# A change to a kernel

A Trainium2 kernel in Tile for eight cores. Each change is traced through the code before it is run; then its result is given, and at the end why.

## The inputs

From the reference program:

~~~python
D_MODEL = 2048
BATCH = 1
SEQ = 256
DEPTH = 2
MIX_WIDTH = D_MODEL
HEAD_DIM = 128
Q_BLOCK = 128
SB_WIDTH = MIX_WIDTH // 2
SB_HEADS = SB_WIDTH // HEAD_DIM
SC_WIDTH = MIX_WIDTH - SB_WIDTH
SC_GROUPS = SC_WIDTH // HEAD_DIM
CONV_WIDTH = 3
CHUNK = 128
SG_WIDTH = MIX_WIDTH // 2
SG_GROUP_DIM = 128
SG_GROUPS = SG_WIDTH // SG_GROUP_DIM
FOX_WIDTH = MIX_WIDTH - SG_WIDTH
FOX_HEADS = FOX_WIDTH // HEAD_DIM
IN_AB = 3 * SB_WIDTH + 3 * SC_WIDTH
IN_CD = 2 * SG_WIDTH + 3 * FOX_WIDTH + FOX_HEADS
D_FF = 5632
EPS = 1e-6
kernel_name = "hybrid_stickbreak_shortconv_chunkgmlp_fox_block"
_drawn_inputs = setup_float32
def setup_float32(seed: int = 0) -> dict:
    key = jax.random.key(0)
    ks = iter(jax.random.split(key, 32))
    f32 = jnp.float32
    def w(shape, fan_in):
        return jax.random.normal(next(ks), shape, f32) * (fan_in ** -0.5)
    def gain(n):
        return 1.0 + 0.02 * jax.random.normal(next(ks), (n,), f32)
    inp = {}
    inp["x"] = jax.random.normal(next(ks), (BATCH, SEQ, D_MODEL), f32)
    inp["l0_mix_norm_g"] = gain(D_MODEL)
    inp["l0_w_in"] = w((D_MODEL, IN_AB), D_MODEL)
    inp["l0_sc_conv_w"] = w((CONV_WIDTH, SC_WIDTH), CONV_WIDTH)
    inp["l0_w_out"] = w((MIX_WIDTH, D_MODEL), MIX_WIDTH)
    inp["l0_ffn_norm_g"] = gain(D_MODEL)
    inp["l0_ffn_up"] = w((D_MODEL, 2 * D_FF), D_MODEL)
    inp["l0_ffn_conv_w"] = w((CONV_WIDTH, 2 * D_FF), CONV_WIDTH)
    inp["l0_ffn_down"] = w((D_FF, D_MODEL), D_FF)
    inp["l1_mix_norm_g"] = gain(D_MODEL)
    inp["l1_w_in"] = w((D_MODEL, IN_CD), D_MODEL)
    inp["l1_fox_b_f"] = 1.0 + 0.5 * jax.random.normal(next(ks), (FOX_HEADS,), f32)
    inp["l1_sg_w"] = w((SG_GROUPS, CHUNK, CHUNK), CHUNK)
    inp["l1_sg_b"] = 1.0 + 0.1 * jax.random.normal(next(ks), (SG_GROUPS, CHUNK), f32)
    inp["l1_sg_norm_g"] = gain(SG_WIDTH)
    inp["l1_w_out"] = w((MIX_WIDTH, D_MODEL), MIX_WIDTH)
    inp["l1_ffn_norm_g"] = gain(D_MODEL)
    inp["l1_ffn_up"] = w((D_MODEL, 2 * D_FF), D_MODEL)
    inp["l1_ffn_conv_w"] = w((CONV_WIDTH, 2 * D_FF), CONV_WIDTH)
    inp["l1_ffn_down"] = w((D_FF, D_MODEL), D_FF)
    inp["final_norm_g"] = gain(D_MODEL)
    return inp
def setup_float32(seed=0):
    import zlib
    import numpy as np
    out = dict(_drawn_inputs(seed))
    spreads = {}
    factors = {'l0_ffn_norm_g': 4.036,
     'l1_mix_norm_g': 4.796,
     'l1_sg_norm_g': 72.167,
     'l1_ffn_norm_g': 23.494,
     'final_norm_g': 23.655,
     'l1_sg_b': 2.948,
     'l1_fox_b_f': 2.993}
    for name, (base, spread) in spreads.items():
        noise = np.random.default_rng([zlib.crc32(name.encode()), seed]).standard_normal(out[name].shape)
        drawn = base * np.exp(spread * noise) if base else spread * noise
        out[name] = __import__('jax').numpy.asarray(drawn.astype(out[name].dtype))
    for name, factor in factors.items():
        out[name] = (out[name] * factor).astype(out[name].dtype)
    return out
def setup_inputs():
    return {k: jnp.asarray(v).astype(jnp.bfloat16) for k, v in setup_float32(0).items()}
~~~

## The kernel

This version passes the check below.

~~~python
from collections import deque
import concourse.bass as bass
from concourse import mybir
BF = mybir.dt.bfloat16
F32 = mybir.dt.float32
ALU = mybir.AluOpType
ACTF = mybir.ActivationFunctionType
AX = mybir.AxisListType
RG = [list(range(8))]
CORES = ("core_a", "core_b", "hbm")
P = 128
D = 2048
EPS = 1e-6
SCALE = 128 ** -0.5
NEG = -1e30
TAB_LOG = "natural_log_exp_and_others"
TAB_GELU = "gelu_apprx_tanh_and_others"
def input_shard_spec():
    return {
        "l0_w_out": (None, CORES),
        "l0_ffn_norm_g": (CORES,),
        "l0_ffn_down": (CORES, None),
        "l1_mix_norm_g": (CORES,),
        "l1_fox_b_f": (CORES,),
        "l1_sg_w": (CORES, None, None),
        "l1_sg_b": (CORES, None),
        "l1_sg_norm_g": (CORES,),
        "l1_w_out": (None, CORES),
        "l1_ffn_norm_g": (CORES,),
        "l1_ffn_down": (CORES, None),
        "final_norm_g": (CORES,),
    }
def kernel(tc, ins, outs):
    nc = tc.nc
    from contextlib import ExitStack
    with ExitStack() as es:
        _body(tc, nc, ins, outs, es)
def _body(tc, nc, ins, outs, es):
    const = es.enter_context(tc.sbuf_pool(name="const", bufs=1))
    wp = es.enter_context(tc.sbuf_pool(name="wp", bufs=1))
    rp = es.enter_context(tc.sbuf_pool(name="rp", bufs=1))
    ap_ = es.enter_context(tc.sbuf_pool(name="ap", bufs=1))
    tp = es.enter_context(tc.sbuf_pool(name="tp", bufs=2))
    pp = es.enter_context(tc.psum_pool(name="pp", bufs=5))
    ps = es.enter_context(tc.psum_pool(name="ps", bufs=3))
    es.enter_context(tc.manual_schedule())
    mm = nc.tensor.matmul
    TR = nc.tensor.transpose
    V = nc.vector
    A = nc.scalar
    G = nc.gpsimd
    def bank(dt=F32):
        return pp.tile([P, 512 if dt == F32 else 1024], dt, name="bank", tag="bank")
    def sbank(dt=F32):
        return ps.tile([P, 512 if dt == F32 else 1024], dt, name="sbank", tag="sbank")
    x = ins["x"]
    prm0 = const.tile([16, P], BF, name="prm0")
    A.dma_start(out=prm0[:], in_=ins["l0_mix_norm_g"].rearrange("(k p) -> k p", p=P))
    xt = wp.tile([P, 2, D], BF, name="xt", tag="wd")
    nc.sync.dma_start(out=xt[:, 0, :], in_=x[0, 0:P, :])
    pid = nc.sync.partition_id()
    quad = pid % 4
    side = pid // 4
    queue = deque()
    hist = []
    SYNC = mybir.DependencyInfo(mybir.DependencyClass.Sync, mybir.DependencyReason.DATA)
    def pump(n, gate=None):
        for i in range(min(n, len(queue))):
            d = queue.popleft()()
            if gate is not None and i == 0:
                tc.add_manual_dep(d.ins, gate.ins.name, SYNC, reason="exchange first")
            if len(hist) >= 3:
                tc.add_manual_dep(d.ins, hist[-3].ins.name, SYNC, reason="bounded prefetch")
            hist.append(d)
    def wload(out, in_):
        queue.append(lambda: nc.sync.dma_start(out=out, in_=in_))
    win0 = []
    for b in range(3):
        t = wp.tile([P, 16, 256], BF, name=f"win0{b}", tag=f"win{b}")
        for kh in range(2):
            src = ins["l0_w_in"][kh * 1024:(kh + 1) * 1024, bass.ds(side * 3072 + quad * 256 + b * 1024, 256)]
            nc.sync.dma_start(out=t[:, 8 * kh:8 * kh + 8, :], in_=src.rearrange("(k p) n -> p k n", p=P))
        win0.append(t)
        if b == 0:
            nc.sync.dma_start(out=xt[:, 1, :], in_=x[0, P:2 * P, :])
    prm = const.tile([32, P], BF, name="prm")
    V.memset(prm[:], 0.0)
    def prow(r, n, src):
        nc.sync.dma_start(out=prm[r:r + n, :], in_=src)
    prow(19, 2, ins["l0_ffn_norm_g"].rearrange("(k p) -> k p", p=P))
    prow(21, 2, ins["l1_mix_norm_g"].rearrange("(k p) -> k p", p=P))
    prow(23, 2, ins["l1_ffn_norm_g"].rearrange("(k p) -> k p", p=P))
    prow(25, 2, ins["final_norm_g"].rearrange("(k p) -> k p", p=P))
    prow(27, 1, ins["l1_sg_norm_g"].rearrange("(k p) -> k p", p=P))
    for s in range(2):
        prow(3 * s, 3, ins["l0_sc_conv_w"][:, bass.ds(quad * 256 + s * P, P)])
    xown = ap_.tile([P, 2, 256], BF, name="xown")
    nc.sync.dma_start(out=xown[:], in_=x[0, :, bass.ds(pid * 256, 256)].rearrange("(h p) n -> p h n", p=P))
    cwsrc = []
    for l in range(2):
        t = const.tile([3, 2, 704], BF, name=f"cw{l}")
        w = ins[f"l{l}_ffn_conv_w"]
        for i in range(2):
            nc.sync.dma_start(out=t[:, i, :], in_=w[:, bass.ds(pid * 704 + i * 5632, 704)])
        cwsrc.append(t)
    wf = const.tile([P, 2, 8], BF, name="wf")
    with nc.allow_non_contiguous_dma(reason="eight forget-gate columns"):
        nc.sync.dma_start(out=wf[:], in_=ins["l1_w_in"][bass.ds(pid * 256, 256), 5120:5128].rearrange("(s p) n -> p s n", p=P))
    sgw = const.tile([P, P], BF, name="sgw")
    nc.sync.dma_start(out=sgw[:], in_=ins["l1_sg_w"][0, :, :])
    sgb = const.tile([P, P], BF, name="sgb")
    nc.sync.dma_start(out=sgb[:], in_=ins["l1_sg_b"][0, :].partition_broadcast(P))
    bfc = const.tile([P, 1], BF, name="bfc")
    nc.sync.dma_start(out=bfc[:], in_=ins["l1_fox_b_f"][:].partition_broadcast(P))
    def load_in1():
        tiles = [wp.tile([P, 16, 256], BF, name=f"win1{j}", tag=f"win{j}") for j in range(3)]
        res = {}
        for j, b in enumerate((1, 2, 3, 4, 0)):
            dst = tiles[j // 2][:, :, (j % 2) * P:(j % 2 + 1) * P]
            src = ins["l1_w_in"][:, bass.ds(pid * P + b * 1024, P)]
            for kh in range(2):
                wload(dst[:, 8 * kh:8 * kh + 8, :],
                      src[1024 * kh:1024 * (kh + 1), :].rearrange("(k p) n -> p k n", p=P))
            res[b] = dst
        return res
    def load_out(l):
        t = wp.tile([P, 16, 256], BF, name=f"wo{l}", tag="wo")
        for k in range(2):
            wload(t[:, 8 * k:8 * k + 8, :],
                  ins[f"l{l}_w_out"][1024 * k:1024 * (k + 1), :].rearrange("(k p) n -> p k n", p=P))
        return t
    def load_up(l):
        res = {}
        w = ins[f"l{l}_ffn_up"]
        for name, off, base, n in (("g1", 0, 0, 384), ("u1", 5632, 0, 384), ("g2", 0, 384, 320), ("u2", 5632, 384, 320)):
            t = wp.tile([P, 16, n], BF, name=f"up{l}{name}", tag=f"up{name}")
            for k in range(4):
                src = w[512 * k:512 * (k + 1), bass.ds(pid * 704 + off + base, n)]
                wload(t[:, 4 * k:4 * k + 4, :], src.rearrange("(k p) n -> p k n", p=P))
            res[name] = t
        res["t"] = wp.tile([P, 16, P], BF, name=f"up{l}t", tag="upt")
        return res
    def load_down(l):
        t = wp.tile([P, 6, D], BF, name=f"wd{l}", tag="wd")
        w = ins[f"l{l}_ffn_down"]
        for k in range(5):
            wload(t[:, k, :], w[k * P:(k + 1) * P, :])
        wload(t[0:64, 5, :], w[640:704, :])
        return t
    def cmask(name, init, fill, op, cm, pat, dt=F32):
        t = const.tile([P, P], dt, name=name)
        G.memset(t[:], init)
        G.affine_select(out=t[:], in_=t[:], compare_op=op, fill=fill, base=0,
                        pattern=[[pat, P]], channel_multiplier=cm)
        return t
    A.preload_act_table_set(TAB_LOG)
    identb = cmask("identb", 0.0, 1.0, ALU.not_equal, 1, -1, BF)
    identf = cmask("identf", 0.0, 1.0, ALU.not_equal, 1, -1)
    mhalf = const.tile([P, 1], F32, name="mhalf")
    V.memset(mhalf[:], -0.5)
    nones = const.tile([P, P], F32, name="nones")
    V.memset(nones[:], -1.0)
    ones1 = const.tile([P, 1], F32, name="ones1")
    V.memset(ones1[:], 1.0)
    vpid = V.partition_id()
    sel8 = const.tile([P, 2, 8], F32, name="sel8")
    V.memset(sel8[:], 0.0)
    V.memset(sel8[:, 0, 0:4], 1.0)
    V.memset(sel8[:, 1, 4:8], 1.0)
    sel = const.tile([P, 2], F32, name="sel")
    V.tensor_copy(out=sel[:].unsqueeze(2), in_=sel8[:, :, bass.ds(vpid, 1)])
    recv_mix = [rp.tile([P, 8, 256], BF, name=f"rmix{h}") for h in range(2)]
    recv_x = [rp.tile([P, 8, 256], BF, name=f"rx{h}") for h in range(2)]
    recv_y = [rp.tile([P, 8, 256], BF, name=f"ry{h}") for h in range(2)]
    recv_ss = [rp.tile([P, 8, 2], F32, name=f"rss{i}") for i in range(8)]
    recv_st = [rp.tile([P, 8, 2], F32, name=f"rst{h}") for h in range(2)]
    cc = es.enter_context(tc.collective(
        replica_groups=RG,
        shared_outs=[t[:] for t in recv_mix + recv_x + recv_y + recv_ss + recv_st],
        sems=26))
    sems = iter(cc.sems)
    negk = cmask("negk", 0.0, NEG, ALU.is_gt, -1, 1, BF)
    tinc = cmask("tinc", -1.0, 0.0, ALU.is_ge, 1, -1)
    def gather(dst, src, pat="R p f -> S p R f"):
        s = next(sems)
        inc = cc.remote_dma_broadcast_einops(dst, src, remote_sem=s, repeat=pat)
        cc.wait_inc(s, inc, acquire=[dst])
    def alltoall(dst, src):
        s = next(sems)
        inc = cc.remote_dma_broadcast_einops(dst, src, remote_sem=s, rearrange="R p S f -> S p R f")
        cc.wait_inc(s, inc, acquire=[dst])
    xres = ap_.tile([P, 2, 256], F32, name="xres")
    def rstd_col(ss_ap):
        col = tp.tile([P, 1], F32, name="rcol")
        V.tensor_scalar(out=col[:], in0=ss_ap, scalar1=1.0 / D, scalar2=EPS, op0=ALU.mult, op1=ALU.add)
        rc = tp.tile([P, 1], F32, name="rc")
        G.tensor_tensor(out=rc[:], in0=col[:], in1=mhalf[:], op=ALU.pow)
        return rc
    def rstd_row(rc):
        b = sbank()
        mm(b[:, 0:P], lhsT=rc[:, 0:1].to_broadcast([P, P]), rhs=identf[:], start=True, stop=True)
        rb = tp.tile([P, P], F32, name="rb")
        A.copy(out=rb[:], in_=b[:, 0:P])
        return rb
    def ss_total(ssg):
        s = tp.tile([P, 2], F32, name="sstot")
        V.tensor_reduce(out=s[:], in_=ssg[:].rearrange("p r o -> p o r"), axis=AX.X, op=ALU.add)
        return s
    ssi = iter(recv_ss)
    prmT = const.tile([P, 32], F32, name="prmT")
    gown = {("ffn", 0): 19, ("mix", 1): 21, ("ffn", 1): 23, ("fin", 0): 25}
    def send_x(h, key):
        pay = tp.tile([P, 2, P], BF, name="xpay")
        gi = gown[key]
        xs = xres[:, :, h * P:(h + 1) * P]
        for s in range(2):
            d = V.tensor_scalar(out=pay[:, s, :], in0=xres[:, s, h * P:(h + 1) * P],
                                scalar1=prmT[:, gi + s:gi + s + 1], scalar2=None, op0=ALU.mult)
        if key[0] != "fin":
            gather(recv_x[h][:], pay[:].rearrange("p s t -> p (s t)"))
        sq = tp.tile([P, 2, P], F32, name="sq")
        A.activation(out=sq[:], in_=xs, func=ACTF.Square)
        dst = next(ssi)
        def rest():
            if key[0] == "fin":
                b = sbank(BF)
                for s in range(2):
                    TR(b[:, s * P:(s + 1) * P], pay[:, s, :], identb[:])
                pay2 = tp.tile([P, 256], BF, name="xpay2")
                V.tensor_copy(out=pay2[:], in_=b[:, 0:256])
                gather(recv_x[h][:], pay2[:])
            b = sbank()
            for s in range(2):
                mm(b[:, 0:1], lhsT=sq[:, s, :], rhs=ones1[:], start=(s == 0), stop=(s == 1), skip_group_check=True)
            if key[0] == "mix":
                for s in range(2):
                    mm(b[:, 8:16], lhsT=pay[:, s, :], rhs=wf[:, s, :], start=False, stop=(s == 1), skip_group_check=True)
                ssp = tp.tile([P, 8, 2], F32, name="ssf")
                A.copy(out=ssp[:, :, 0], in_=b[:, 0:1].to_broadcast([P, 8]))
                e = A.copy(out=ssp[:, :, 1], in_=b[:, 8:16])
                alltoall(dst[:], ssp[:])
            else:
                ssp = tp.tile([P, 2], F32, name="ssp")
                e = A.copy(out=ssp[:], in_=b[:, 0:1].to_broadcast([P, 2]))
                gather(dst[:], ssp[:])
            return e
        return dst, rest, d
    ut = ap_.tile([P, 11, 258], F32, name="ut")
    g0 = const.tile([P, 16], F32, name="g0")
    b = sbank(BF)
    TR(b[:, 0:16], prm0[:], identb[0:16, 0:16])
    V.tensor_copy(out=g0[:], in_=b[:, 0:16])
    hT, rst0, rcs = [], [None] * 2, []
    def xpose(h):
        t = wp.tile([P, 16, P], BF, name=f"hT{h}", tag=f"hT{h}")
        for c in range(2):
            b = sbank(BF)
            for j in range(8):
                kb = c * 8 + j
                TR(b[:, j * P:(j + 1) * P], xt[:, h, kb * P:(kb + 1) * P], identb[:])
            if (h, c) == (0, 1):
                for j in range(8):
                    A.activation(out=t[:, 8 + j, :], in_=b[:, j * P:(j + 1) * P], func=ACTF.Copy, scale=g0[:, 8 + j:9 + j])
            else:
                V.tensor_tensor(out=t[:, c * 8:c * 8 + 8, :], in0=b[:].rearrange("p (k t) -> p k t", k=8),
                                in1=g0[:, c * 8:c * 8 + 8].unsqueeze(2).to_broadcast([P, 8, P]), op=ALU.mult)
        hT.append(t)
        junk = ut[:].rearrange("p a b -> p (a b)")[:, 0:D]
        ss = tp.tile([P, 1], F32, name="ss0")
        A.activation(out=junk, in_=xt[:, h, :], func=ACTF.Square, accum_out=ss[:])
        rcs.append(rstd_col(ss[:]))
    pqk = [bank(), bank()]
    pv = [bank(), bank()]
    def in0(h, blk, cb):
        dst = pqk[h][:, (2 * blk + cb) * P:(2 * blk + cb + 1) * P] if blk < 2 else pv[h][:, cb * P:(cb + 1) * P]
        for kb in range(16):
            mm(dst, lhsT=win0[blk][:, kb, cb * P:(cb + 1) * P], rhs=hT[h][:, kb, :],
               start=(kb == 0), stop=(kb == 15), skip_group_check=True)
    xpose(0)
    in0(0, 0, 0)
    in0(0, 0, 1)
    in0(0, 1, 0)
    xpose(1)
    rst0[0] = rstd_row(rcs[0])
    in0(0, 1, 1)
    in0(0, 2, 0)
    in0(0, 2, 1)
    rst0[1] = rstd_row(rcs[1])
    q0t, k0t, v0t, a0t, z0 = [None] * 2, [None] * 2, [None] * 2, [None] * 2, [None] * 2
    vTt, payA, rsq = [None] * 2, [None] * 2, [None] * 2
    cx = ap_.tile([P, 2, 2 + 256], F32, name="cx")
    V.memset(cx[:, :, 0:2], 0.0)
    scw = lambda s, j: prmT[:, 3 * s + j:3 * s + j + 1]
    bc2 = lambda t: t[:].unsqueeze(1).to_broadcast([P, 2, P])
    v3 = lambda ap: ap.rearrange("p (s t) -> p s t", t=P)
    def att_evac(h):
        rb = rst0[h]
        q0t[h] = tp.tile([P, 2, P], BF, name="q")
        V.scalar_tensor_tensor(out=q0t[h][:], in0=v3(pqk[h][:, 0:256]), scalar=SCALE, in1=bc2(rb), op0=ALU.mult, op1=ALU.mult)
        k0t[h] = ap_.tile([P, 2, P], BF, name=f"k0{h}")
        V.tensor_tensor(out=k0t[h][:], in0=v3(pqk[h][:, 256:512]), in1=bc2(rb), op=ALU.mult)
        vTt[h] = tp.tile([P, 2, P], BF, name="vT")
        V.tensor_tensor(out=vTt[h][:], in0=v3(pv[h][:, 0:256]), in1=bc2(rb), op=ALU.mult)
    def att_z(h):
        z = z0[h] = sbank()
        nb = h + 1
        first = True
        for hd in range(2):
            for kb in range(nb):
                sl = z[:, (hd * nb + kb) * P:(hd * nb + kb + 1) * P]
                mm(sl, lhsT=k0t[kb][:, hd, :], rhs=q0t[h][:, hd, :], start=first, stop=False, skip_group_check=True)
                first = False
            mm(sl, lhsT=identb[:], rhs=negk[:], start=False, stop=True, skip_group_check=True)
        b = sbank(BF)
        for hd in range(2):
            TR(b[:, hd * P:(hd + 1) * P], vTt[h][:, hd, :], identb[:])
        n = 256 * nb
        az = ap_.tile([P, 512], F32, name="az")
        A.activation(out=az[:, 0:n], in_=z[:, 0:n], func=ACTF.Abs)
        A.activation(out=az[:, 0:n], in_=az[:, 0:n], func=ACTF.Exp, scale=-1.0)
        A.activation(out=az[:, 0:n], in_=az[:, 0:n], func=ACTF.Ln, bias=1.0)
        v0t[h] = ap_.tile([P, 2, P], BF, name=f"v0{h}")
        A.copy(out=v0t[h][:], in_=v3(b[:, 0:256]))
        return az
    def att_sp(h, az):
        n = 256 * (h + 1)
        V.scalar_tensor_tensor(out=az[:, 0:n], in0=z0[h][:, 0:n], scalar=0.0, in1=az[:, 0:n], op0=ALU.max, op1=ALU.add)
    def att_cum(h, az):
        z = z0[h]
        nb = h + 1
        n = 256 * nb
        mm(z[:, 0:n], lhsT=tinc[:], rhs=az[:, 0:n], start=False, stop=True, skip_group_check=True)
        if h:
            for hd in range(2):
                mm(z[:, 2 * hd * P:(2 * hd + 1) * P], lhsT=nones[:], rhs=az[:, (2 * hd + 1) * P:(2 * hd + 2) * P],
                   start=False, stop=True, skip_group_check=True)
        a0t[h] = ap_.tile([P, 512], BF, name="a0")
        A.activation(out=a0t[h][:, 0:n], in_=z[:, 0:n], func=ACTF.Exp)
    def att_av(h):
        nb = h + 1
        o = sbank()
        for hd in range(2):
            for kb in range(nb):
                mm(o[:, hd * P:(hd + 1) * P], lhsT=v0t[kb][:, hd, :], rhs=a0t[h][:, (hd * nb + kb) * P:(hd * nb + kb + 1) * P],
                   start=(kb == 0), stop=(kb == nb - 1), skip_group_check=True)
        payA[h] = ap_.tile([P, 2, P], F32, name="payA")
        A.activation(out=payA[h][:], in_=v3(o[:, 0:256]), func=ACTF.Copy, scale=sel[:, 0:1])
    cvy = [None, None]
    def conv_in(h):
        T = h * P
        rb2 = tp.tile([P, P], F32, name="rb2")
        V.tensor_tensor(out=rb2[:], in0=rst0[h][:], in1=rst0[h][:], op=ALU.mult)
        cxs = cx[:, :, 2 + T:2 + T + P]
        V.tensor_tensor(out=cxs, in0=v3(pv[h][:, 0:256]), in1=bc2(rb2), op=ALU.mult)
        V.tensor_tensor(out=cxs, in0=v3(pqk[h][:, 256:512]), in1=cxs, op=ALU.mult)
        y = cvy[h] = tp.tile([P, 2, P], F32, name="yc")
        for s in range(2):
            A.activation(out=y[:, s, :], in_=cx[:, s, T:T + P], func=ACTF.Copy, scale=scw(s, 0))
    def conv_mid(h):
        T = h * P
        y = cvy[h]
        for s in range(2):
            for j in (1, 2):
                V.scalar_tensor_tensor(out=y[:, s, :], in0=cx[:, s, T + j:T + j + P], scalar=scw(s, j), in1=y[:, s, :], op0=ALU.mult, op1=ALU.add)
        gb = tp.tile([P, 2, P], F32, name="gb")
        V.scalar_tensor_tensor(out=gb[:], in0=v3(pqk[h][:, 0:256]), scalar=sel[:, 1:2], in1=bc2(rst0[h]), op0=ALU.mult, op1=ALU.mult)
        V.tensor_tensor(out=y[:], in0=y[:], in1=gb[:], op=ALU.mult)
    def mix_send(h):
        pay = tp.tile([P, 2, P], BF, name="mpay")
        d = V.tensor_tensor(out=pay[:], in0=cvy[h][:], in1=payA[h][:], op=ALU.add)
        gather(recv_mix[h][:], pay[:].rearrange("p s t -> p (s t)"))
        return d
    def load_params():
        b = sbank(BF)
        TR(b[:, 0:32], prm[:], identb[0:32, 0:32])
        V.tensor_copy(out=prmT[:], in_=b[:, 0:32])
        b = sbank(BF)
        for h in range(2):
            for s in range(2):
                TR(b[:, (s * 2 + h) * P:(s * 2 + h + 1) * P], xown[:, h, s * P:(s + 1) * P], identb[:])
        V.tensor_copy(out=xres[:], in_=b[:, 0:512].rearrange("p (s t) -> p s t", s=2))
    def convw(l):
        t = cwsrc[l]
        b = sbank(BF)
        for i in range(2):
            for j in range(5):
                TR(b[:, (2 * j + i) * 4:(2 * j + i) * 4 + 3], t[:, i, j * P:(j + 1) * P], identb[0:3, 0:3])
            TR(b[64 * i:64 * i + 64, 40:43], t[:, i, 640:704], identb[0:3, 0:3])
        o = const.tile([P, 44], F32, name=f"cwT{l}")
        V.tensor_copy(out=o[:].rearrange("p (i c) -> p i c", c=4)[:, :, 0:3],
                      in_=b[:, 0:44].rearrange("p (i c) -> p i c", c=4)[:, :, 0:3])
        return o
    wo0 = load_out(0)
    up0 = load_up(0)
    wdn0 = load_down(0)
    pump(6)
    att_evac(0)
    in0(1, 0, 0)
    az0 = att_z(0)
    load_params()
    in0(1, 0, 1)
    conv_in(0)
    in0(1, 1, 0)
    att_sp(0, az0)
    att_cum(0, az0)
    in0(1, 1, 1)
    att_av(0)
    conv_mid(0)
    pump(3, mix_send(0))
    in0(1, 2, 0)
    in0(1, 2, 1)
    att_evac(1)
    az1 = att_z(1)
    conv_in(1)
    cw0 = convw(0)
    cw1 = convw(1)
    att_sp(1, az1)
    def outproj(h, wo, kmap):
        b = sbank()
        for kb in range(16):
            R, s = kmap(kb)
            for cb in range(2):
                mm(b[:, cb * P:(cb + 1) * P], lhsT=wo[:, kb, cb * P:(cb + 1) * P],
                   rhs=recv_mix[h][:, R, s * P:(s + 1) * P],
                   start=(kb == 0 and cb == 0), stop=(kb == 15), skip_group_check=True)
        xs = xres[:, :, h * P:(h + 1) * P]
        V.tensor_tensor(out=xs, in0=b[:, 0:256].rearrange("p (s t) -> p s t", s=2), in1=xs, op=ALU.add)
    km0 = lambda kb: (kb // 2, kb % 2)
    km1 = lambda kb: (kb % 8, kb // 8)
    acts = []
    for h in range(2):
        t = ap_.tile([P, 6, P], BF, name=f"act{h}")
        acts.append(t)
    G.memset(acts[0][64:128, 5, :], 0.0)
    G.memset(acts[1][64:128, 5, :], 0.0)
    rbs = {}
    def up_mm(h, bk, w, cw, ssg=None, hooks={}):
        rhs = lambda kb: recv_x[h][:, kb // 2, (kb % 2) * P:(kb % 2 + 1) * P]
        def lhs(i, kb):
            if i == 10:
                return w["t"][:, kb, :]
            n = "gu"[i % 2]
            j = i // 2
            if j < 3:
                return w[n + "1"][:, kb, j * P:(j + 1) * P]
            return w[n + "2"][:, kb, (j - 3) * P:(j - 2) * P]
        blocks = list(range(4 * bk, min(4 * bk + 4, 11)))
        nb = len(blocks)
        b = bank()
        for j, i in enumerate(blocks):
            for kb in range(16):
                mm(b[:, j * P:(j + 1) * P], lhsT=lhs(i, kb), rhs=rhs(kb), start=(kb == 0), stop=(kb == 15))
            if j in hooks:
                hooks[j]()
        if bk == 0:
            rbs[h] = rstd_row(rstd_col(ss_total(ssg)[:, 0:1]))
        return [h, bk, b, blocks, cw]
    def up_ev1(st):
        h, bk, b, blocks, cw = st
        T = h * P
        nb = len(blocks)
        V.tensor_tensor(out=ut[:, 4 * bk:4 * bk + nb, 2 + T:2 + T + P],
                        in0=b[:, 0:nb * P].rearrange("p (j t) -> p j t", j=nb),
                        in1=rbs[h][:].unsqueeze(1).to_broadcast([P, nb, P]), op=ALU.mult)
        c = tp.tile([P, 4, P], F32, name="cv")
        st.append(c)
        for j, i in enumerate(blocks):
            A.activation(out=c[:, j, :], in_=ut[:, i, T:T + P], func=ACTF.Copy, scale=cw[:, 4 * i:4 * i + 1])
    def up_ev2(st):
        h, bk, b, blocks, cw, c = st
        T = h * P
        for j, i in enumerate(blocks):
            for tap in (1, 2):
                V.scalar_tensor_tensor(out=c[:, j, :], in0=ut[:, i, T + tap:T + tap + P],
                                       scalar=cw[:, 4 * i + tap:4 * i + tap + 1], in1=c[:, j, :],
                                       op0=ALU.mult, op1=ALU.add)
        sg = tp.tile([P, 2, P], F32, name="sg")
        def gate(th, g, u, out):
            A.activation(out=th, in_=g, func=ACTF.Tanh, scale=0.5)
            V.scalar_tensor_tensor(out=th, in0=th, scalar=1.0, in1=g, op0=ALU.add, op1=ALU.mult)
            V.scalar_tensor_tensor(out=out, in0=th, scalar=0.5, in1=u, op0=ALU.mult, op1=ALU.mult)
        if bk < 2:
            cv = c[:].rearrange("p (a b) t -> p a b t", b=2)
            gate(sg[:], cv[:, :, 0, :], cv[:, :, 1, :], acts[h][:, 2 * bk:2 * bk + 2, :])
        else:
            ct = tp.tile([64, P], F32, name="ct")
            A.copy(out=ct[:], in_=c[64:128, 2, :])
            gate(sg[:, 0, :], c[:, 0, :], c[:, 1, :], acts[h][:, 4, :])
            gate(sg[0:64, 1, :], c[0:64, 2, :], ct[:], acts[h][0:64, 5, :])
    def up_ev(st):
        up_ev1(st)
        up_ev2(st)
    def tail_copy(w):
        V.tensor_copy(out=w["t"][:, :, 0:64], in_=w["g2"][:, :, 256:320])
        V.tensor_copy(out=w["t"][:, :, 64:128], in_=w["u2"][:, :, 256:320])
    ysend = [wp.tile([P, 8, 256], BF, name=f"ys{h}", tag=f"hT{h}") for h in range(2)]
    def down_init():
        return {}
    def down(h, wd, units, bs):
        for bk, k0, k1 in units:
            if bk not in bs:
                bs[bk] = bank()
            b = bs[bk]
            for j in range(4):
                nb = 4 * bk + j
                for kk in range(k0, k1):
                    mm(b[:, j * P:(j + 1) * P], lhsT=wd[:, kk, nb * P:(nb + 1) * P], rhs=acts[h][:, kk, :],
                       start=(kk == 0 and j == 0), stop=(kk == 5), skip_group_check=True)
            if k1 == 6:
                dst = ysend[h][:, 2 * bk:2 * bk + 2, :]
                src = b[:].rearrange("p (r f) -> p r f", r=2)
                if bk % 2 == 0:
                    e = V.tensor_copy(out=dst, in_=src)
                else:
                    e = A.copy(out=dst, in_=src)
        return e if units[-1][2] == 6 else None
    def ysum(h):
        b = sbank()
        for r in range(8):
            mm(b[:, 0:256], lhsT=identb[:], rhs=recv_y[h][:, r, :], start=(r == 0), stop=(r == 7))
        xs = xres[:, :, h * P:(h + 1) * P]
        V.tensor_tensor(out=xs, in0=b[:, 0:256].rearrange("p (s t) -> p s t", s=2), in1=xs, op=ALU.add)
    G.memset(wdn0[64:128, 5, :], 0.0)
    G.memset(ut[:, :, 0:2], 0.0)
    negq = cmask("negq", 0.0, NEG, ALU.is_ge, 1, -1, BF)
    tgt = cmask("tgt", 1.0, 0.0, ALU.is_gt, 1, -1)
    tle = cmask("tle", -1.0, 0.0, ALU.is_ge, -1, 1)
    wmask = cmask("wmask", 1.0, 0.0, ALU.is_ge, -1, 1)
    win1 = {}
    k1, vv1, lf1 = [None, None], [None, None], [None, None]
    wsT = const.tile([P, P], BF, name="wsT")
    sgg = prmT[:, 27:28]
    m1 = [dict(), dict()]
    def wst():
        b = sbank(BF)
        TR(b[:, 0:P], sgw[:], identb[:])
        V.tensor_tensor(out=wsT[:], in0=b[:, 0:P], in1=wmask[:], op=ALU.mult)
    def in1(h, ssg, ups):
        d = m1[h]
        bv, bu, b3 = bank(), bank(), bank()
        xk = lambda kb: recv_x[h][:, kb // 2, (kb % 2) * P:(kb % 2 + 1) * P]
        def tokmajor(dst, blk):
            for kb in range(16):
                mm(dst, lhsT=xk(kb), rhs=win1[blk][:, kb, :], start=(kb == 0), stop=(kb == 15), skip_group_check=True)
        def featmajor(dst, blk):
            for kb in range(16):
                mm(dst, lhsT=win1[blk][:, kb, :], rhs=xk(kb), start=(kb == 0), stop=(kb == 15), skip_group_check=True)
        tokmajor(bv[:, 0:P], 1)
        featmajor(b3[:, 0:P], 2)
        tot = ss_total(ssg)
        rc = rstd_col(tot[:, 0:1])
        rb = rstd_row(rc)
        featmajor(b3[:, P:256], 3)
        tokmajor(b3[:, 256:384], 4)
        up_ev1(ups)
        gv = ap_.tile([P, P], F32, name=f"gv{h}")
        stt = tp.tile([P, 2], F32, name="stt")
        A.activation(out=gv[:], in_=bv[:, 0:P], func=ACTF.Gelu_apprx_tanh, scale=rc[:], accum_out=stt[:, 0:1])
        junk = tp.tile([P, P], F32, name="junk2")
        A.activation(out=junk[:], in_=gv[:], func=ACTF.Square, accum_out=stt[:, 1:2])
        gather(recv_st[h][:], stt[:])
        f = tp.tile([P, 1], F32, name="f")
        V.scalar_tensor_tensor(out=f[:], in0=tot[:, 1:2], scalar=rc[:], in1=bfc[:], op0=ALU.mult, op1=ALU.add)
        up_ev2(ups)
        A.preload_act_table_set(TAB_LOG)
        fa = tp.tile([P, 1], F32, name="fa")
        A.activation(out=fa[:], in_=f[:], func=ACTF.Abs)
        A.activation(out=fa[:], in_=fa[:], func=ACTF.Exp, scale=-1.0)
        A.activation(out=fa[:], in_=fa[:], func=ACTF.Ln, bias=1.0)
        q = tp.tile([P, P], BF, name="q1")
        V.scalar_tensor_tensor(out=q[:], in0=b3[:, 0:P], scalar=SCALE, in1=rb[:], op0=ALU.mult, op1=ALU.mult)
        k = ap_.tile([P, P], BF, name=f"k1{h}")
        V.tensor_tensor(out=k[:], in0=b3[:, P:256], in1=rb[:], op=ALU.mult)
        lf = ap_.tile([P, 1], F32, name=f"lf{h}")
        V.scalar_tensor_tensor(out=lf[:], in0=f[:], scalar=0.0, in1=fa[:], op0=ALU.min, op1=ALU.subtract)
        vv = ap_.tile([P, P], BF, name=f"vv{h}")
        V.tensor_scalar(out=vv[:], in0=b3[:, 256:384], scalar1=rc[:], scalar2=None, op0=ALU.mult)
        k1[h], lf1[h], vv1[h] = k, lf, vv
        featmajor(bu[:, 0:P], 0)
        lg = sbank()
        for kb in range(h + 1):
            mm(lg[:, kb * P:(kb + 1) * P], lhsT=q[:], rhs=k1[kb][:], start=(kb == 0), stop=False, skip_group_check=True)
        mm(lg[:, h * P:(h + 1) * P], lhsT=identb[:], rhs=negq[:], start=False, stop=False, skip_group_check=True)
        for kb in range(h + 1):
            mm(lg[:, kb * P:(kb + 1) * P], lhsT=lf1[kb][:, 0:1].to_broadcast([P, P]), rhs=(tgt if kb == 0 else tle)[:],
               start=False, stop=True, skip_group_check=True)
        n = (h + 1) * P
        nmx = tp.tile([P, 1], F32, name="nmx")
        V.tensor_reduce(out=nmx[:], in_=lg[:, 0:n], axis=AX.X, op=ALU.max, negate=True)
        p = tp.tile([P, 256], F32, name="pexp")
        sm = tp.tile([P, 1], F32, name="sm")
        A.activation(out=p[:, 0:n], in_=lg[:, 0:n], func=ACTF.Exp, bias=nmx[:], accum_out=sm[:])
        A.preload_act_table_set(TAB_GELU)
        tot2 = tp.tile([P, 2], F32, name="tot")
        V.tensor_reduce(out=tot2[:], in_=recv_st[h][:].rearrange("p r s -> p s r"), axis=AX.X, op=ALU.add)
        V.tensor_scalar(out=tot2[:], in0=tot2[:], scalar1=1.0 / 1024, scalar2=None, op0=ALU.mult)
        var = tp.tile([P, 1], F32, name="var")
        V.tensor_tensor(out=var[:], in0=tot2[:, 0:1], in1=tot2[:, 0:1], op=ALU.mult)
        V.tensor_tensor(out=var[:], in0=tot2[:, 1:2], in1=var[:], op=ALU.subtract)
        V.tensor_scalar(out=var[:], in0=var[:], scalar1=0.0, scalar2=EPS, op0=ALU.max, op1=ALU.add)
        G.tensor_tensor(out=var[:], in0=var[:], in1=mhalf[:], op=ALU.pow)
        us = tp.tile([P, P], F32, name="us")
        V.tensor_tensor(out=us[:], in0=bu[:, 0:P], in1=rb[:], op=ALU.mult)
        gu = ap_.tile([P, P], BF, name=f"gu{h}")
        A.activation(out=gu[:], in_=us[:], func=ACTF.Gelu_apprx_tanh)
        V.reciprocal(out=sm[:], in_=sm[:])
        pb_ = tp.tile([P, 256], BF, name="pb")
        V.tensor_scalar(out=pb_[:, 0:n], in0=p[:, 0:n], scalar1=sm[:], scalar2=None, op0=ALU.mult)
        d["vn"] = vn = tp.tile([P, P], BF, name="vn")
        V.tensor_scalar(out=vn[:], in0=gv[:], scalar1=tot2[:, 0:1], scalar2=var[:], op0=ALU.subtract, op1=ALU.mult)
        d.update(pb=pb_, gu=gu)
    def mix1_a(h):
        d = m1[h]
        n = (h + 1) * P
        tb = sbank(BF)
        for kb in range(h + 1):
            TR(tb[:, kb * P:(kb + 1) * P], d["pb"][:, kb * P:(kb + 1) * P], identb[:])
        d["pT"] = pT = tp.tile([P, 256], BF, name="pT")
        A.copy(out=pT[:, 0:n], in_=tb[:, 0:n])
    def mix1_b(h):
        d = m1[h]
        o = sbank()
        for kb in range(h + 1):
            mm(o[:, 0:P], lhsT=vv1[kb][:], rhs=d["pT"][:, kb * P:(kb + 1) * P], start=(kb == 0), stop=(kb == h), skip_group_check=True)
        mm(o[:, P:256], lhsT=d["vn"][:], rhs=wsT[:], start=True, stop=True, skip_group_check=True)
        pay = tp.tile([P, 2, P], BF, name="mpay")
        A.copy(out=pay[:, 1, :], in_=o[:, 0:P])
        m2 = tp.tile([P, P], F32, name="m2")
        V.scalar_tensor_tensor(out=m2[:], in0=o[:, P:256], scalar=sgg, in1=sgb[:], op0=ALU.mult, op1=ALU.add)
        e = V.tensor_tensor(out=pay[:, 0, :], in0=m2[:], in1=d["gu"][:], op=ALU.mult)
        gather(recv_mix[h][:], pay[:].rearrange("p s t -> p (s t)"))
        return e
    def finish(h):
        s = rstd_col(ss_total(fin[h])[:, 0:1])
        o = wp.tile([P, D], BF, name=f"o{h}", tag=f"win{h}")
        V.tensor_scalar(out=o[:], in0=recv_x[h][:].rearrange("p r f -> p (r f)"), scalar1=s[:], scalar2=None, op0=ALU.mult)
        nc.sync.dma_start(out=outs[0][0, h * P:(h + 1) * P, :], in_=o[:])
    ssx, rest, pay_done = {}, {}, {}
    def out_send(h, wo, km, key):
        outproj(h, wo, km)
        ssx[h], rest[h], pay_done[h] = send_x(h, key)
    def y_send(h, key):
        ysum(h)
        ssx[h], rest[h], pay_done[h] = send_x(h, key)
    def units(k0, k1):
        return [(bk, k0, k1) for bk in range(4)]
    wst()
    out_send(0, wo0, km0, ("ffn", 0))
    pump(2, pay_done[0])
    att_cum(1, az1)
    att_av(1)
    A.preload_act_table_set(TAB_GELU)
    rest[0]()
    conv_mid(1)
    pump(5, mix_send(1))
    win1.update(load_in1())
    wo1 = load_out(1)
    st = up_mm(0, 0, up0, cw0, ssx[0])
    out_send(1, wo0, km0, ("ffn", 0))
    pump(2, pay_done[1])
    up_ev(st)
    tail_copy(up0)
    st = up_mm(0, 1, up0, cw0, hooks={0: lambda: pump(100, rest[1]())})
    up_ev(st)
    st = up_mm(0, 2, up0, cw0)
    up_ev(st)
    st = up_mm(1, 0, up0, cw0, ssx[1])
    bs = {}
    down(0, wdn0, units(0, 2) + units(2, 4), bs)
    up_ev(st)
    down(0, wdn0, units(4, 6), bs)
    alltoall(recv_y[0][:], ysend[0][:])
    up1 = load_up(1)
    wdn1 = load_down(1)
    st = up_mm(1, 1, up0, cw0)
    y_send(0, ("mix", 1))
    up_ev(st)
    st = up_mm(1, 2, up0, cw0, hooks={0: lambda: rest[0]()})
    in1(0, ssx[0], st)
    bs = {}
    down(1, wdn0, units(0, 2)[0:2], bs)
    mix1_a(0)
    down(1, wdn0, units(0, 2)[2:4], bs)
    pump(8, mix1_b(0))
    down(1, wdn0, units(2, 4), bs)
    out_send(0, wo1, km1, ("ffn", 1))
    pump(2, pay_done[0])
    down(1, wdn0, units(4, 6)[0:2], bs)
    e = rest[0]()
    down(1, wdn0, units(4, 6)[2:4], bs)
    pump(100, e)
    G.memset(wdn1[64:128, 5, :], 0.0)
    alltoall(recv_y[1][:], ysend[1][:])
    st = up_mm(0, 0, up1, cw1, ssx[0])
    y_send(1, ("mix", 1))
    up_ev(st)
    tail_copy(up1)
    st = up_mm(0, 1, up1, cw1, hooks={0: lambda: rest[1]()})
    in1(1, ssx[1], st)
    st = up_mm(0, 2, up1, cw1, hooks={0: lambda: mix1_a(1), 1: lambda: mix1_b(1)})
    up_ev(st)
    bs = {}
    down(0, wdn1, units(0, 2) + units(2, 4), bs)
    out_send(1, wo1, km1, ("ffn", 1))
    down(0, wdn1, units(4, 6)[0:2], bs)
    rest[1]()
    down(0, wdn1, units(4, 6)[2:4], bs)
    alltoall(recv_y[0][:], ysend[0][:])
    st = up_mm(1, 0, up1, cw1, ssx[1])
    y_send(0, ("fin", 0))
    up_ev(st)
    fin = [ssx[0], None]
    st = up_mm(1, 1, up1, cw1, hooks={0: lambda: rest[0]()})
    up_ev(st)
    finish(0)
    st = up_mm(1, 2, up1, cw1)
    up_ev(st)
    bs = {}
    down(1, wdn1, units(0, 2) + units(2, 4) + units(4, 6), bs)
    alltoall(recv_y[1][:], ysend[1][:])
    y_send(1, ("fin", 0))
    rest[1]()
    fin[1] = ssx[1]
    finish(1)
~~~

## The check

Each version is built for the chip and then run in the instruction-level simulator with its race detector on. The run must end, and the outputs must be finite and agree with the reference within bounds. A version can fail by a data race, a semaphore race, a deadlock, NaN or inf, wrong values, a read of memory that it has not written, or a refusal by the build. The simulator fills memory that was never written with NaN and refuses most reads of bytes that still belong to an earlier tile. Tile gives a tile its slot at its first write; tiles of one tag take their slots in the order in which the code first writes them, while other ready work may be reordered; a deadlock over slots is found when the kernel is built.

## Change 1, to the kernel above

~~~diff
--- before.py
+++ after.py
@@ -66,52 +66,57 @@
     SYNC = mybir.DependencyInfo(mybir.DependencyClass.Sync, mybir.DependencyReason.DATA)
     def pump(n, gate=None):
         for i in range(min(n, len(queue))):
-            d = queue.popleft()()
+            d = queue.popleft()[1]()
             if gate is not None and i == 0:
                 tc.add_manual_dep(d.ins, gate.ins.name, SYNC, reason="exchange first")
             if len(hist) >= 3:
                 tc.add_manual_dep(d.ins, hist[-3].ins.name, SYNC, reason="bounded prefetch")
             hist.append(d)
-    def wload(out, in_):
-        queue.append(lambda: nc.sync.dma_start(out=out, in_=in_))
+            trickle(1)
+    def wload(out, in_, key):
+        queue.append((key, lambda: nc.sync.dma_start(out=out, in_=in_)))
+    def need(key):
+        while any(k == key for k, _ in queue):
+            pump(1)
+    prm = const.tile([32, P], BF, name="prm")
+    V.memset(prm[:], 0.0)
+    xown = ap_.tile([P, 2, 256], BF, name="xown")
+    cwsrc = [const.tile([3, 2, 704], BF, name=f"cw{l}") for l in range(2)]
+    wf = const.tile([P, 2, 8], BF, name="wf")
+    sgw = const.tile([P, P], BF, name="sgw")
+    sgb = const.tile([P, P], BF, name="sgb")
+    bfc = const.tile([P, 1], BF, name="bfc")
+    small = deque()
+    def sload(out, in_):
+        small.append((out, in_))
+    def trickle(n):
+        for _ in range(min(n, len(small))):
+            out, in_ = small.popleft()
+            with nc.allow_non_contiguous_dma(reason="small parameters"):
+                nc.sync.dma_start(out=out, in_=in_)
+    for s in range(2):
+        sload(prm[3 * s:3 * s + 3, :], ins["l0_sc_conv_w"][:, bass.ds(quad * 256 + s * P, P)])
+    for r, n, k in ((19, 2, "l0_ffn_norm_g"), (21, 2, "l1_mix_norm_g"), (23, 2, "l1_ffn_norm_g"), (25, 2, "final_norm_g"), (27, 1, "l1_sg_norm_g")):
+        sload(prm[r:r + n, :], ins[k].rearrange("(k p) -> k p", p=P))
+    sload(xown[:], x[0, :, bass.ds(pid * 256, 256)].rearrange("(h p) n -> p h n", p=P))
+    for l in range(2):
+        for i in range(2):
+            sload(cwsrc[l][:, i, :], ins[f"l{l}_ffn_conv_w"][:, bass.ds(pid * 704 + i * 5632, 704)])
+    sload(sgw[:], ins["l1_sg_w"][0, :, :])
+    sload(sgb[:], ins["l1_sg_b"][0, :].partition_broadcast(P))
+    sload(bfc[:], ins["l1_fox_b_f"][:].partition_broadcast(P))
+    sload(wf[:], ins["l1_w_in"][bass.ds(pid * 256, 256), 5120:5128].rearrange("(s p) n -> p s n", p=P))
     win0 = []
     for b in range(3):
         t = wp.tile([P, 16, 256], BF, name=f"win0{b}", tag=f"win{b}")
         for kh in range(2):
             src = ins["l0_w_in"][kh * 1024:(kh + 1) * 1024, bass.ds(side * 3072 + quad * 256 + b * 1024, 256)]
             nc.sync.dma_start(out=t[:, 8 * kh:8 * kh + 8, :], in_=src.rearrange("(k p) n -> p k n", p=P))
+            if b:
+                trickle(2)
         win0.append(t)
         if b == 0:
             nc.sync.dma_start(out=xt[:, 1, :], in_=x[0, P:2 * P, :])
-    prm = const.tile([32, P], BF, name="prm")
-    V.memset(prm[:], 0.0)
-    def prow(r, n, src):
-        nc.sync.dma_start(out=prm[r:r + n, :], in_=src)
-    prow(19, 2, ins["l0_ffn_norm_g"].rearrange("(k p) -> k p", p=P))
-    prow(21, 2, ins["l1_mix_norm_g"].rearrange("(k p) -> k p", p=P))
-    prow(23, 2, ins["l1_ffn_norm_g"].rearrange("(k p) -> k p", p=P))
-    prow(25, 2, ins["final_norm_g"].rearrange("(k p) -> k p", p=P))
-    prow(27, 1, ins["l1_sg_norm_g"].rearrange("(k p) -> k p", p=P))
-    for s in range(2):
-        prow(3 * s, 3, ins["l0_sc_conv_w"][:, bass.ds(quad * 256 + s * P, P)])
-    xown = ap_.tile([P, 2, 256], BF, name="xown")
-    nc.sync.dma_start(out=xown[:], in_=x[0, :, bass.ds(pid * 256, 256)].rearrange("(h p) n -> p h n", p=P))
-    cwsrc = []
-    for l in range(2):
-        t = const.tile([3, 2, 704], BF, name=f"cw{l}")
-        w = ins[f"l{l}_ffn_conv_w"]
-        for i in range(2):
-            nc.sync.dma_start(out=t[:, i, :], in_=w[:, bass.ds(pid * 704 + i * 5632, 704)])
-        cwsrc.append(t)
-    wf = const.tile([P, 2, 8], BF, name="wf")
-    with nc.allow_non_contiguous_dma(reason="eight forget-gate columns"):
-        nc.sync.dma_start(out=wf[:], in_=ins["l1_w_in"][bass.ds(pid * 256, 256), 5120:5128].rearrange("(s p) n -> p s n", p=P))
-    sgw = const.tile([P, P], BF, name="sgw")
-    nc.sync.dma_start(out=sgw[:], in_=ins["l1_sg_w"][0, :, :])
-    sgb = const.tile([P, P], BF, name="sgb")
-    nc.sync.dma_start(out=sgb[:], in_=ins["l1_sg_b"][0, :].partition_broadcast(P))
-    bfc = const.tile([P, 1], BF, name="bfc")
-    nc.sync.dma_start(out=bfc[:], in_=ins["l1_fox_b_f"][:].partition_broadcast(P))
     def load_in1():
         tiles = [wp.tile([P, 16, 256], BF, name=f"win1{j}", tag=f"win{j}") for j in range(3)]
         res = {}
@@ -120,14 +125,14 @@
             src = ins["l1_w_in"][:, bass.ds(pid * P + b * 1024, P)]
             for kh in range(2):
                 wload(dst[:, 8 * kh:8 * kh + 8, :],
-                      src[1024 * kh:1024 * (kh + 1), :].rearrange("(k p) n -> p k n", p=P))
+                      src[1024 * kh:1024 * (kh + 1), :].rearrange("(k p) n -> p k n", p=P), ("in", 1))
             res[b] = dst
         return res
     def load_out(l):
         t = wp.tile([P, 16, 256], BF, name=f"wo{l}", tag="wo")
         for k in range(2):
             wload(t[:, 8 * k:8 * k + 8, :],
-                  ins[f"l{l}_w_out"][1024 * k:1024 * (k + 1), :].rearrange("(k p) n -> p k n", p=P))
+                  ins[f"l{l}_w_out"][1024 * k:1024 * (k + 1), :].rearrange("(k p) n -> p k n", p=P), ("out", l))
         return t
     def load_up(l):
         res = {}
@@ -136,7 +141,7 @@
             t = wp.tile([P, 16, n], BF, name=f"up{l}{name}", tag=f"up{name}")
             for k in range(4):
                 src = w[512 * k:512 * (k + 1), bass.ds(pid * 704 + off + base, n)]
-                wload(t[:, 4 * k:4 * k + 4, :], src.rearrange("(k p) n -> p k n", p=P))
+                wload(t[:, 4 * k:4 * k + 4, :], src.rearrange("(k p) n -> p k n", p=P), (name, l))
             res[name] = t
         res["t"] = wp.tile([P, 16, P], BF, name=f"up{l}t", tag="upt")
         return res
@@ -144,8 +149,8 @@
         t = wp.tile([P, 6, D], BF, name=f"wd{l}", tag="wd")
         w = ins[f"l{l}_ffn_down"]
         for k in range(5):
-            wload(t[:, k, :], w[k * P:(k + 1) * P, :])
-        wload(t[0:64, 5, :], w[640:704, :])
+            wload(t[:, k, :], w[k * P:(k + 1) * P, :], ("down", l))
+        wload(t[0:64, 5, :], w[640:704, :], ("down", l))
         return t
     def cmask(name, init, fill, op, cm, pat, dt=F32):
         t = const.tile([P, P], dt, name=name)
@@ -393,7 +398,7 @@
     wo0 = load_out(0)
     up0 = load_up(0)
     wdn0 = load_down(0)
-    pump(6)
+    pump(8)
     att_evac(0)
     in0(1, 0, 0)
     az0 = att_z(0)
@@ -434,6 +439,8 @@
     G.memset(acts[0][64:128, 5, :], 0.0)
     G.memset(acts[1][64:128, 5, :], 0.0)
     rbs = {}
+    def prep(h, ssg):
+        rbs[h] = rstd_row(rstd_col(ss_total(ssg)[:, 0:1]))
     def up_mm(h, bk, w, cw, ssg=None, hooks={}):
         rhs = lambda kb: recv_x[h][:, kb // 2, (kb % 2) * P:(kb % 2 + 1) * P]
         def lhs(i, kb):
@@ -452,9 +459,10 @@
                 mm(b[:, j * P:(j + 1) * P], lhsT=lhs(i, kb), rhs=rhs(kb), start=(kb == 0), stop=(kb == 15))
             if j in hooks:
                 hooks[j]()
-        if bk == 0:
-            rbs[h] = rstd_row(rstd_col(ss_total(ssg)[:, 0:1]))
+        if ssg is not None:
+            prep(h, ssg)
         return [h, bk, b, blocks, cw]
+    pend = []
     def up_ev1(st):
         h, bk, b, blocks, cw = st
         T = h * P
@@ -466,31 +474,38 @@
         st.append(c)
         for j, i in enumerate(blocks):
             A.activation(out=c[:, j, :], in_=ut[:, i, T:T + P], func=ACTF.Copy, scale=cw[:, 4 * i:4 * i + 1])
+        flush()
     def up_ev2(st):
         h, bk, b, blocks, cw, c = st
         T = h * P
-        for j, i in enumerate(blocks):
-            for tap in (1, 2):
+        for tap in (1, 2):
+            for j, i in enumerate(blocks):
                 V.scalar_tensor_tensor(out=c[:, j, :], in0=ut[:, i, T + tap:T + tap + P],
                                        scalar=cw[:, 4 * i + tap:4 * i + tap + 1], in1=c[:, j, :],
                                        op0=ALU.mult, op1=ALU.add)
         sg = tp.tile([P, 2, P], F32, name="sg")
         def gate(th, g, u, out):
             A.activation(out=th, in_=g, func=ACTF.Tanh, scale=0.5)
-            V.scalar_tensor_tensor(out=th, in0=th, scalar=1.0, in1=g, op0=ALU.add, op1=ALU.mult)
-            V.scalar_tensor_tensor(out=out, in0=th, scalar=0.5, in1=u, op0=ALU.mult, op1=ALU.mult)
+            pend.append((th, g, u, out))
         if bk < 2:
             cv = c[:].rearrange("p (a b) t -> p a b t", b=2)
             gate(sg[:], cv[:, :, 0, :], cv[:, :, 1, :], acts[h][:, 2 * bk:2 * bk + 2, :])
         else:
             ct = tp.tile([64, P], F32, name="ct")
+            gate(sg[:, 0, :], c[:, 0, :], c[:, 1, :], acts[h][:, 4, :])
             A.copy(out=ct[:], in_=c[64:128, 2, :])
-            gate(sg[:, 0, :], c[:, 0, :], c[:, 1, :], acts[h][:, 4, :])
             gate(sg[0:64, 1, :], c[0:64, 2, :], ct[:], acts[h][0:64, 5, :])
+    def flush():
+        for th, g, u, out in pend:
+            V.scalar_tensor_tensor(out=th, in0=th, scalar=1.0, in1=g, op0=ALU.add, op1=ALU.mult)
+        for th, g, u, out in pend:
+            V.scalar_tensor_tensor(out=out, in0=th, scalar=0.5, in1=u, op0=ALU.mult, op1=ALU.mult)
+        pend.clear()
     def up_ev(st):
         up_ev1(st)
         up_ev2(st)
-    def tail_copy(w):
+    def tail_copy(w, l):
+        need(("u2", l))
         V.tensor_copy(out=w["t"][:, :, 0:64], in_=w["g2"][:, :, 256:320])
         V.tensor_copy(out=w["t"][:, :, 64:128], in_=w["u2"][:, :, 256:320])
     ysend = [wp.tile([P, 8, 256], BF, name=f"ys{h}", tag=f"hT{h}") for h in range(2)]
@@ -573,6 +588,7 @@
         V.tensor_tensor(out=k[:], in0=b3[:, P:256], in1=rb[:], op=ALU.mult)
         lf = ap_.tile([P, 1], F32, name=f"lf{h}")
         V.scalar_tensor_tensor(out=lf[:], in0=f[:], scalar=0.0, in1=fa[:], op0=ALU.min, op1=ALU.subtract)
+        flush()
         vv = ap_.tile([P, P], BF, name=f"vv{h}")
         V.tensor_scalar(out=vv[:], in0=b3[:, 256:384], scalar1=rc[:], scalar2=None, op0=ALU.mult)
         k1[h], lf1[h], vv1[h] = k, lf, vv
@@ -644,61 +660,74 @@
         ssx[h], rest[h], pay_done[h] = send_x(h, key)
     def units(k0, k1):
         return [(bk, k0, k1) for bk in range(4)]
+    trickle(100)
     wst()
     out_send(0, wo0, km0, ("ffn", 0))
-    pump(2, pay_done[0])
+    pump(3, pay_done[0])
     att_cum(1, az1)
     att_av(1)
     A.preload_act_table_set(TAB_GELU)
     rest[0]()
     conv_mid(1)
-    pump(5, mix_send(1))
+    pump(4, mix_send(1))
     win1.update(load_in1())
     wo1 = load_out(1)
+    need(("u1", 0))
     st = up_mm(0, 0, up0, cw0, ssx[0])
     out_send(1, wo0, km0, ("ffn", 0))
-    pump(2, pay_done[1])
-    up_ev(st)
-    tail_copy(up0)
-    st = up_mm(0, 1, up0, cw0, hooks={0: lambda: pump(100, rest[1]())})
-    up_ev(st)
-    st = up_mm(0, 2, up0, cw0)
-    up_ev(st)
-    st = up_mm(1, 0, up0, cw0, ssx[1])
+    pump(1, pay_done[1])
+    up_ev(st)
+    tail_copy(up0, 0)
+    st = up_mm(0, 1, up0, cw0, hooks={0: lambda: pump(9, rest[1]())})
+    up_ev(st)
+    st = up_mm(0, 2, up0, cw0, hooks={0: lambda: prep(1, ssx[1])})
+    up_ev(st)
+    st = up_mm(1, 0, up0, cw0)
+    up_ev1(st)
+    need(("down", 0))
     bs = {}
     down(0, wdn0, units(0, 2) + units(2, 4), bs)
-    up_ev(st)
-    down(0, wdn0, units(4, 6), bs)
+    up_ev2(st)
+    e = down(0, wdn0, units(4, 6), bs)
     alltoall(recv_y[0][:], ysend[0][:])
     up1 = load_up(1)
     wdn1 = load_down(1)
+    pump(3, e)
     st = up_mm(1, 1, up0, cw0)
     y_send(0, ("mix", 1))
-    up_ev(st)
-    st = up_mm(1, 2, up0, cw0, hooks={0: lambda: rest[0]()})
+    pump(1, pay_done[0])
+    up_ev(st)
+    st = up_mm(1, 2, up0, cw0, hooks={0: lambda: pump(10, rest[0]())})
+    need(("in", 1))
     in1(0, ssx[0], st)
     bs = {}
     down(1, wdn0, units(0, 2)[0:2], bs)
     mix1_a(0)
     down(1, wdn0, units(0, 2)[2:4], bs)
-    pump(8, mix1_b(0))
+    pump(2, mix1_b(0))
     down(1, wdn0, units(2, 4), bs)
+    need(("out", 1))
     out_send(0, wo1, km1, ("ffn", 1))
-    pump(2, pay_done[0])
+    pump(1, pay_done[0])
     down(1, wdn0, units(4, 6)[0:2], bs)
     e = rest[0]()
-    down(1, wdn0, units(4, 6)[2:4], bs)
-    pump(100, e)
+    pump(1, e)
+    e = down(1, wdn0, units(4, 6)[2:4], bs)
+    alltoall(recv_y[1][:], ysend[1][:])
+    pump(3, e)
     G.memset(wdn1[64:128, 5, :], 0.0)
-    alltoall(recv_y[1][:], ysend[1][:])
+    need(("u1", 1))
     st = up_mm(0, 0, up1, cw1, ssx[0])
     y_send(1, ("mix", 1))
-    up_ev(st)
-    tail_copy(up1)
-    st = up_mm(0, 1, up1, cw1, hooks={0: lambda: rest[1]()})
+    pump(1, pay_done[1])
+    up_ev(st)
+    tail_copy(up1, 1)
+    st = up_mm(0, 1, up1, cw1, hooks={0: lambda: pump(100, rest[1]())})
     in1(1, ssx[1], st)
     st = up_mm(0, 2, up1, cw1, hooks={0: lambda: mix1_a(1), 1: lambda: mix1_b(1)})
     up_ev(st)
+    flush()
+    need(("down", 1))
     bs = {}
     down(0, wdn1, units(0, 2) + units(2, 4), bs)
     out_send(1, wo1, km1, ("ffn", 1))
@@ -712,9 +741,10 @@
     fin = [ssx[0], None]
     st = up_mm(1, 1, up1, cw1, hooks={0: lambda: rest[0]()})
     up_ev(st)
+    st = up_mm(1, 2, up1, cw1)
+    up_ev(st)
+    flush()
     finish(0)
-    st = up_mm(1, 2, up1, cw1)
-    up_ev(st)
     bs = {}
     down(1, wdn1, units(0, 2) + units(2, 4) + units(4, 6), bs)
     alltoall(recv_y[1][:], ysend[1][:])
~~~

### Trace

1. The hunks in diff order.
   - `pump` pops `(key, fn)` and calls `trickle(1)`; `need(key)` is new.
   - The `prm`, `xown`, `cwsrc`, `wf`, `sgw`, `sgb` and `bfc` loads go through a `small` deque.
   - `wload` takes a key; the first `pump(6)` becomes `pump(8)`.
   - `prep` is split out of `up_mm`, which now calls it when `ssg` is given.
   - The gate's two Vector steps move into `pend`/`flush` (tags `cv`, `sg`, `ct`; `acts`), and the taps are reordered.
   - `tail_copy` calls `need`; `in1` calls `flush`.
   - The driver has new pump counts, gates and `need` calls. `up_ev1`, `finish(0)` and `alltoall(recv_y[1]...)` move.

2. Is every small parameter written before its first read? The deque holds 2 conv rows, 5 gain rows, `xown`, 4 `cwsrc` halves, `sgw`, `sgb`, `bfc` and `wf`, which is 16. The `win0` loop calls `trickle(2)` at b=1 and b=2 for both `kh`, so 8 go out: all of `prm` and `xown`. `pump(8)` has 24 queued loads (2 + 16 + 6), so it runs 8 trips and trickles the other 8. All 16 precede `load_params()`, `convw`, `wst()` and `send_x`. `V.memset(prm[:], 0.0)` precedes the row loads, so rows 6 to 18 are zeros. Later `trickle(100)` finds nothing.

3. Does a layer 0 weight get read before its load is issued?
   - `pump(8)`: wo 2, g1 4, u1 2. `pump(3, mix_send(0))`: u1 complete, g2 1. `pump(3, pay_done[0])`: g2 complete. `pump(4, mix_send(1))`: u2 complete.
   - `up_mm(0, 0)` reads g1 and u1 only (j = 0, 1). `tail_copy(up0, 0)` reads g2 and u2, both issued, and writes `t` before `up_mm(0, 2)` reads it.
   - 6 down loads remain, then 10 "in" and 2 "out". `pump(1)` takes one down load; `pump(9, rest[1]())` takes the other 5 and 4 "in". `need(("down", 0))` adds none.
   - `wdn0[64:128, 5, :]` is zeroed by the memset, so `down` reads no unwritten rows.

4. Can a layer 1 load be issued while the old tile of its tag still has later readers, so the sync queue waits on something behind it?
   - After `load_up(1)` and `load_down(1)` the queue is 6 in, 2 out, 16 up, 6 down. `pump(3, e)` leaves 3 in; `pump(1, pay_done[0])` leaves 2.
   - The hook in `up_mm(1, 2)` pumps 10: 2 in, 2 out, g1 4, u1 2. The old g1 and u1 were last read by `up_mm(1, 1)` (i = 4, 5, so j = 2), already issued. `up_mm(1, 2)` itself reads g2, u2 and `t`. `wo0` was last read in the layer 0 `out_send(1)`; the `win0` tiles were read out by `in0`.
   - `pump(2, mix1_b(0))` completes u1. Then 1, 1 and 3 give g2 4 and u2 1, after `up_mm(1, 2)`, the last reader of those tags.
   - `pump(1, pay_done[1])` makes u2 2, and `tail_copy(up1, 1)` pumps the other 2 through `need` before its copies.
   - The 6 down loads go out under `pump(100, rest[1]())`. `wdn1` is first written by its memset, after the last layer 0 `down(1, ...)`.
   Every slot wait points to an earlier instruction.

5. Could the manual dependencies form a cycle? Each gate (`mix_send`, `mix1_b`, `pay_done`, `rest`, the copy returned by `down`) is created before the pump that uses it, and `hist[-3]` is older. `down` returns `e` only when its last unit ends at 6, and both captured calls do. In the hook, `rest[0]()` is evaluated before the pump runs. No edge points forward.

6. Does `down` ever read `acts` before the deferred `flush` wrote it?
   - Layer 0, h=0: `ev2` of bk 0 fills `pend`; `ev1` of bk 1 writes blocks 0:2; `ev1` of bk 2 writes 2:4; `up_ev1` of (1, 0) writes 4 and 5. The first `down(0, ...)` comes after it.
   - h=1: bk 0 is flushed by the `ev1` of bk 1, bk 1 by `up_ev1(ups)` in `in1`, bk 2 by the `flush()` after `lf`, before `down(1, ...)`.
   - Layer 1, h=0: bk 0 and bk 1 inside `in1(1, ...)`, bk 2 by the explicit `flush()` before `down(0, ...)`. h=1: the explicit `flush()` after bk 2 precedes `down(1, ...)`.
   All producers precede their reads.

7. Is a tile in `pend` recycled before the flush? `tp` has two slots per tag. With c(bk 0) pending in slot 0, `ev1` of bk 1 puts its c in slot 1 and then flushes; the third c takes slot 0 afterwards. `sg` is allocated in `ev2`, after that flush. `ct` occurs once per three banks. In `flush`, both Vector steps follow the ACT Tanh, and the ACT `ct` copy was issued earlier, so the engines cannot wait on each other in a ring. All SBUF inputs start at partition 0 (`c[0:64]`, `sg[0:64]`, `ct`), so the Trainium skill's VectorE page, with its hang for inputs starting in different quadrants, is not met.

8. Does the earlier `prep(1, ssx[1])` evict a live `rb`? `rst0` took slots 0 and 1, with last use in `conv_mid(1)`. `rbs[0]` takes slot 0 and `rbs[1]` slot 1, so `up_ev` of (0, 2) still finds `rbs[0]`. `in1(0)` takes slot 0 after that read, and `rbs[1]` survives in slot 1 for `up_ev1(ups)`. In layer 1, `rbs[0]` takes slot 1 and `in1(1)` slot 0. `ssx[1]` is sent and acquired by `rest[1]()` in the preceding `up_mm(0, 1)` hook. Layer 1 `up_mm(1, 0)` still passes `ssg`.

9. Are PSUM banks sufficient? `up_ev1` of (1, 0) reads its bank before `down(0, ...)` takes four of five. `in1` holds three plus the pending up bank, which is four. The `prep` inside the hook uses an `sbank`, a separate pool, released by the copy to `rb`. No new shared bank appears, so the collision rule on the Trainium skill's PSUM page gains no new case.

10. Can a remote write land on a receive buffer still being read? `recv_x[0]` for ("mix", 1) is sent only after `ysum(0)`, which needs every core's `recv_y[0]` data, produced after that core's `up_mm(0, 2)`. `recv_x[1]` follows the same chain through `down(1, ...)`. Moving `alltoall(recv_y[1]...)` ahead of the memset keeps it after the `ysend[1]` copies. `finish(0)` is later, but nothing writes `recv_x[0]` after the final gather, and its `o0` takes `win0` after `in1(1)`. Gather order and count are unchanged.

11. Tile sizes are unchanged and the tap loop keeps tap 1 before tap 2 for each block. The riskiest new access is the read of `acts` in `down` against the deferred gates; the `flush()` calls in `up_ev1`, in `in1` and before the layer 1 `down` calls close it. No fault was found; the forecast is a pass.

Verdict before the run: it passes the check (chance of passing: 88 in 100).

### Result

The version passed the check.

## Why change 1 passed

A near version read memory that it had not written, or went out of bounds:

~~~text
concourse.bass_interp.WorkerFailure: Worker process crashed during simulation: 1 (exit code 1), 2 (exit code 1), 3 (exit code 1), 4 (exit code 1), 5 (exit code 1), 6 (exit code 1), 7 (exit code 1), 8 (exit code 1)
Worker 1 raised RuntimeError: Attempt to read data for sbuf tensor up1u2_1232 (id: 129) accessed memory that's potentially conflicting with
- up0u2_384 (line 138, id: 63)
(The other workers' errors are in this exception's `raised`, and on stderr.)
~~~

From that version to this one (the hunks that bear on the fault; 9 others are left out):

~~~diff
--- before.py
+++ after.py
@@ -67,5 +67,5 @@
     def pump(n, gate=None):
         for i in range(min(n, len(queue))):
-            d = queue.popleft()()
+            d = queue.popleft()[1]()
             if gate is not None and i == 0:
                 tc.add_manual_dep(d.ins, gate.ins.name, SYNC, reason="exchange first")
@@ -74,6 +74,9 @@
             hist.append(d)
             trickle(1)
-    def wload(out, in_):
-        queue.append(lambda: nc.sync.dma_start(out=out, in_=in_))
+    def wload(out, in_, key):
+        queue.append((key, lambda: nc.sync.dma_start(out=out, in_=in_)))
+    def need(key):
+        while any(k == key for k, _ in queue):
+            pump(1)
     prm = const.tile([32, P], BF, name="prm")
     V.memset(prm[:], 0.0)
@@ -139,5 +142,5 @@
             for k in range(4):
                 src = w[512 * k:512 * (k + 1), bass.ds(pid * 704 + off + base, n)]
-                wload(t[:, 4 * k:4 * k + 4, :], src.rearrange("(k p) n -> p k n", p=P))
+                wload(t[:, 4 * k:4 * k + 4, :], src.rearrange("(k p) n -> p k n", p=P), (name, l))
             res[name] = t
         res["t"] = wp.tile([P, 16, P], BF, name=f"up{l}t", tag="upt")
@@ -502,5 +505,6 @@
         up_ev1(st)
         up_ev2(st)
-    def tail_copy(w):
+    def tail_copy(w, l):
+        need(("u2", l))
         V.tensor_copy(out=w["t"][:, :, 0:64], in_=w["g2"][:, :, 256:320])
         V.tensor_copy(out=w["t"][:, :, 64:128], in_=w["u2"][:, :, 256:320])
@@ -708,9 +717,10 @@
     pump(3, e)
     G.memset(wdn1[64:128, 5, :], 0.0)
+    need(("u1", 1))
     st = up_mm(0, 0, up1, cw1, ssx[0])
     y_send(1, ("mix", 1))
     pump(1, pay_done[1])
     up_ev(st)
-    tail_copy(up1)
+    tail_copy(up1, 1)
     st = up_mm(0, 1, up1, cw1, hooks={0: lambda: pump(100, rest[1]())})
     in1(1, ssx[1], st)
~~~

The weak place is `tail_copy(up1, 1)`, whose second copy reads `w["u2"][:, :, 256:320]`, all 16 k-blocks, while the loads of that tile are issued by counted pumps. After `load_down(1)` the queue holds 30 loads: 6 "in", 2 "out", 4 each of g1, u1, g2, u2, and 6 down. The pumps before the copy take 3, 1, 10, 2, 1, 1, 3 and 1, which is 22. Those are all of "in", "out", g1, u1 and g2, and two of the four u2 loads, so k-blocks 8 to 15 of `up1u2` are not yet written.

In this version `need(("u2", l))` at the head of `tail_copy` finds two u2 keys left and pumps both, so the loads precede the read in the code and Tile orders the copy after them.

The near version lacks that line; the pump counts that its printed hunks show are the same, and nine hunks are left out. Its message names `up1u2_1232` read over bytes that may still belong to `up0u2_384`, the earlier tile of tag `upu2`. The rule comes from the message and the stated check: most reads of bytes that still belong to an earlier tile are refused, this copy's among them. With these counts every other `need` pumps nothing; this one alone acts. What a chip would compute from the near version is not run.

The trace in hindsight. The forecast was right. Step 4 decided it: it counted u2 at 2 of 4 after `pump(1, pay_done[1])` and had `tail_copy(up1, 1)` pump "the other 2 through `need` before its copies", the exact read that failed in the near version. Step 11 called the deferred gates' `acts` read the riskiest access; the near run broke at the u2 read instead, which step 4 had already closed. The pass settles the simulator's view of slot reuse, `rb` rotation and receive-buffer order in steps 7, 8 and 10. No step rested on left-out lines.

To carry over. When queued prefetch loads are issued by counted pumps and the counts change, total the issued loads at each first read of a tile, copies over all k-blocks such as `tail_copy` included. Then see whether a drain keyed to that tile covers the remainder.
